# A change to a kernel

A Trainium2 kernel in raw Bass. Each change is traced through the code before it is run; then its result is given, and at the end why.

## The inputs

From the reference program:

~~~python
D_MODEL = 2048
BATCH = 1
SEQ = 512
DEPTH = 1
GLA_HEADS = 4
GLA_DK = 128
GLA_DV = 256
GLA_RANK = 16
GLA_GATE_NORM = 16.0
GLA_CHUNK = 64
SWA_HEADS = 16
SWA_KV_HEADS = 2
SWA_HEAD_DIM = 64
WINDOW = 128
ROPE_THETA = 10000.0
D_FF = 5632
CONV_WIDTH = 3
EPS = 1e-6
NEG_INF = -1e30
GLA_QK_W = GLA_HEADS * GLA_DK
GLA_V_W = GLA_HEADS * GLA_DV
SWA_Q_W = SWA_HEADS * SWA_HEAD_DIM
SWA_KV_W = SWA_KV_HEADS * SWA_HEAD_DIM
MIX_WIDTH = GLA_V_W + SWA_Q_W
IN_SPLITS = (GLA_QK_W, GLA_QK_W, GLA_V_W, GLA_V_W, GLA_RANK, SWA_Q_W, SWA_KV_W, SWA_KV_W)
IN_WIDTH = GLA_QK_W * 2 + GLA_V_W * 2 + GLA_RANK + SWA_Q_W + SWA_KV_W * 2
kernel_name = "hymba_gla_swa_sink_convffn"
_drawn_inputs = setup_inputs
def setup_inputs(seed: int = 0) -> dict:
    key = jax.random.key(seed)
    ks = jax.random.split(key, 18)
    f32 = jnp.float32
    def nrm(k, shape, scale):
        return jax.random.normal(k, shape, dtype=f32) * scale
    x = jax.random.normal(ks[0], (BATCH, SEQ, D_MODEL), dtype=f32)
    offset = jax.random.randint(ks[1], (BATCH, 1), 0, 1024, dtype=jnp.int32)
    positions = offset + jnp.arange(SEQ, dtype=jnp.int32)[None, :]
    return {
        "x": x,
        "positions": positions,
        "attn_norm": 1.0 + nrm(ks[2], (DEPTH, D_MODEL), 0.02),
        "w_in": nrm(ks[3], (DEPTH, D_MODEL, IN_WIDTH), D_MODEL ** -0.5),
        "w_a_up": nrm(ks[4], (DEPTH, GLA_RANK, GLA_QK_W), GLA_RANK ** -0.5),
        "b_a_up": nrm(ks[5], (DEPTH, GLA_QK_W), 0.1),
        "gla_norm": 1.0 + nrm(ks[6], (DEPTH, GLA_DV), 0.02),
        "sinks": nrm(ks[7], (DEPTH, SWA_HEADS), 0.5),
        "w_out": nrm(ks[8], (DEPTH, MIX_WIDTH, D_MODEL), MIX_WIDTH ** -0.5),
        "ffn_norm": 1.0 + nrm(ks[9], (DEPTH, D_MODEL), 0.02),
        "w_gate": nrm(ks[10], (DEPTH, D_MODEL, D_FF), D_MODEL ** -0.5),
        "w_up": nrm(ks[11], (DEPTH, D_MODEL, D_FF), D_MODEL ** -0.5),
        "conv_w": nrm(ks[12], (DEPTH, CONV_WIDTH, D_FF), CONV_WIDTH ** -0.5),
        "conv_b": nrm(ks[13], (DEPTH, D_FF), 0.01),
        "w_down": nrm(ks[14], (DEPTH, D_FF, D_MODEL), D_FF ** -0.5),
        "final_norm": 1.0 + nrm(ks[15], (D_MODEL,), 0.02),
    }
def setup_inputs(seed=0):
    import zlib
    import numpy as np
    out = dict(_drawn_inputs(seed))
    spreads = {}
    factors = {'attn_norm': 3.042,
     'b_a_up': 2.957,
     'gla_norm': 6.344,
     'sinks': 64.0,
     'ffn_norm': 3.981,
     'conv_b': 30.061,
     'final_norm': 7.564}
    for name, (base, spread) in spreads.items():
        noise = np.random.default_rng([zlib.crc32(name.encode()), seed]).standard_normal(out[name].shape)
        drawn = base * np.exp(spread * noise) if base else spread * noise
        out[name] = __import__('jax').numpy.asarray(drawn.astype(out[name].dtype))
    for name, factor in factors.items():
        out[name] = (out[name] * factor).astype(out[name].dtype)
    return out
~~~

## The kernel

This version passes the check below. Parts that the changes do not touch are left out, as marked.

~~~python
from contextlib import ExitStack
import numpy as np
import concourse.bass as bass
from concourse import mybir
F32 = mybir.dt.float32
F32R = mybir.dt.float32r
I32 = mybir.dt.int32
U32 = mybir.dt.uint32
ALU = mybir.AluOpType
ACT = mybir.ActivationFunctionType
AX = mybir.AxisListType
P = 128
SEQ, DM = 512, 2048
TT = SEQ // P
KT = DM // P
NW = 512
QC = 4
GH, DK, DV, RANK, CH = 4, 128, 256, 16, 64
NCH = SEQ // CH
SH, KVH, HD, WIN = 16, 2, 64, 128
THETA, EPS, NEG = 10000.0, 1e-6, -1e30
DFF = 5632
FB = DFF // NW
FT = DFF // P
C_GQ, C_GK, C_GV, C_GG = 0, 512, 1024, 2048
C_GA = 3072
C_SQ = C_GA + RANK
C_SK = C_SQ + SH * HD
SMALL = RANK + 2 * KVH * HD
Q_KQ = 4
Q_REST = Q_KQ + 8
Q_OUT = 36
Q_FFN = Q_OUT + 16
Q_LOOP = Q_FFN + 8
Q_LAST = Q_LOOP + 12 * (FB - 1)
Q_END = Q_LAST + 4
LAST = ((0, 2), (1, 2), (0, 3), (1, 3), (2, 2), (2, 3), (3, 2), (3, 3))
S_PREP = 64
S_GLA = 72
S_KROPE = 84
S_QROPE = (97, 113)
S_SWA = 106
UNITS = KVH * TT * 4
R_ATTN, R_FFN, R_GN, R_BA, R_ALL = 0, 16, 32, 34, 38
TWO_PI = 6.283185307179586
# ... lines 46 to 48 left out
MAGIC = 12582912.0
PI_IN = 3.1415925
Y_ACT = 768
def unit_of(u):
    return u // 16, (u % 16) // 4, 4 * (u // 16) + u % 4
def loaded(q):
    return 16 * (q // 2 + 1) + 32 * min(q // 2 + 1, 2)
def build(nc, x, positions, attn_norm, w_in, w_a_up, b_a_up, gla_norm, sinks, w_out, ffn_norm,
# ... lines 57 to 59 left out
    def place(name, shape, dt=F32, at=None):
        size = 4 * int(np.prod(shape[1:]))
        off = top[0] if at is None else at
        if at is None:
            top[0] += (size + 31) // 32 * 32
        return nc.alloc_sbuf_tensor_at(name, shape, dt, offset=off), off
    raw, _ = place("raw", [P, 2, QC * NW])
    whi, _ = place("whi", [P, 2, QC * NW], F32R)
    wlo, _ = place("wlo", [P, 2, QC * NW], F32R)
    ahi, _ = place("actT_hi", [P, KT, SEQ], F32R)
    alo, _ = place("actT_lo", [P, KT, SEQ], F32R)
# ... lines 71 to 111 left out
    S, _ = place("S", [P, 2, DV])
    sT, _ = place("sT", [P, 2, P])
    on, _ = place("on", [P, 2, DV])
# ... lines 115 to 130 left out
    psA = ctx.enter_context(nc.psum_tensor("psA", [P, 4, 512], F32))
    psB = ctx.enter_context(nc.psum_tensor("psB", [P, 4, 512], F32))
    ps = (psA, psB)
    def sem(name):
        return ctx.enter_context(nc.semaphore(name))
    raw_loaded = [sem(f"raw_loaded{i}") for i in range(2)]
    hi_done, lo_done = sem("hi_done"), sem("lo_done")
    quad_used = sem("quad_used")
    x_loaded = [sem(f"x_loaded{n}") for n in range(4)]
# ... lines 140 to 178 left out
    def pf_after(G):
        return 3 + 4 * G
    def quad(t, slot, width=NW):
        return t[:, slot, 0:QC * width].rearrange("p (c n) -> p c n", c=QC)
    def proj_full(eng, G, f):
        if f < 3:
            before = 0 if isinstance(G, int) and G == 0 else 3 * G - 1
            eng.wait_ge(proj_done, before + f + 1)
        else:
            eng.wait_ge(quad_used, 4 * G + 4)
    def bank_full(eng, g, f, q_last):
        if f < 3:
            eng.wait_ge(bank_done, 3 * g + f + 1)
        else:
            eng.wait_ge(quad_used, q_last + 1)
    block = ctx.enter_context(nc.Block())
    @block.sync
    def _(sp):
        def load(q, src, slot, first=False):
            sp.lower_ap_dma(src)
            if not first:
                sp.wait_ge(lo_done, q - 1)
            sp.dma_start(quad(raw, slot), src).then_inc(raw_loaded[slot], 16)
        def load_narrow(q):
            if q >= 2:
                sp.wait_ge(lo_done, q - 1)
            dst = quad(raw, q % 2, SMALL)
            rows = w_in_r[:, QC * q:QC * q + QC, :]
            for to, col, n in ((0, C_SK, P), (P, C_GA, RANK), (P + RANK, C_SK + P, P)):
                sp.dma_start(dst[:, :, to:to + n], rows[:, :, col:col + n]).then_inc(raw_loaded[q % 2], 16)
# ... lines 209 to 226 left out
        for n, (col, _) in enumerate(groups):
            for j in range(4):
                load(Q_REST + 4 * n + j, w_in_r[:, QC * j:QC * j + QC, col:col + NW], j % 2)
        with sp.Fori(0, 4) as n:
            for j in range(4):
                kt = (8 + QC * j) % KT
                load(Q_OUT + 4 * n + j, w_out_r[:, kt:kt + QC, bass.ts(n, NW)], j % 2)
        for m, w in enumerate((w_gate_r, w_up_r)):
            for j in range(4):
# ... lines 236 to 252 left out
    def _(pool):
        steps = [0]
        def step(ins):
            steps[0] += 1
            ins.then_inc(pool_step, 1)
            pool.wait_ge(pool_step, steps[0])
# ... lines 259 to 279 left out
        def inverse_root(n, val, res):
            pool.wait_ge(ms_ready, n + 1)
            pool.tensor_tensor(res, val, mhalf[:, 0:1], ALU.pow).then_inc(rstd_ready, 1)
        for t in range(TT):
            inverse_root(t, ms[:, t:t + 1], rstd[:, t:t + 1])
        def swa_q_lo(u):
            _, n, tile = unit_of(u)
            pool.wait_ge(q_hi, u + 1)
            for e in range(2):
                rows, other = slice(HD * e, HD * e + HD), slice(HD * (1 - e), HD * (1 - e) + HD)
                ins = pool.tensor_tensor(qs[other, u % 3, e, :], sq[rows, tile, P * n:P * n + P],
                                        qs[rows, u % 3, e, :].bitcast(F32), ALU.subtract)
            ins.then_inc(q_lo, 1)
        for n in range(GH * TT):
# ... lines 294 to 303 left out
        def scale_silu(b):
            for j in range(4):
                pool.wait_ge(silu_done, 4 * b + j + 1)
                pool.tensor_tensor(sg[:, j, :], sg[:, j, :], rB[:, :], ALU.mult).then_inc(silu_scaled, 1)
# ... lines 308 to 311 left out
        pool.wait_ge(gain_loaded, 16)
        def gain(t, n, count):
            pool.wait_ge(sq_sum, count)
            col = slice(NW * n, NW * n + NW)
            pool.tensor_tensor(hres[:, t, col], hres[:, t, col], fgain[:, col], ALU.mult).then_inc(hg_ready, 1)
        for n in range(2):
# ... lines 318 to 325 left out
    def _(act):
        def split_hi(q, slot, n=QC * NW, used=True):
            act.wait_ge(raw_loaded[slot], loaded(q) if isinstance(q, int) else 8 * (q - slot) + 80)
            if used:
                act.wait_ge(quad_used, q - 1)
            act.activation(whi[:, slot, 0:n], raw[:, slot, 0:n], ACT.Copy).then_inc(hi_done, 1)
        def square_sum(t, n, count, j):
            if not isinstance(count, int) or count >= 2:
                act.wait_ge(sq_sum, count - 1)
            act.activation(junk[:, j, :], hres[:, t, NW * n:NW * n + NW], ACT.Square,
                           accum_out=ss[:, t, n:n + 1]).then_inc(sq_sum, 1)
        def u_split_hi(r, ft):
            act.wait_ge(u_turned, KT * r + ft + 1)
            act.activation(ahi[:, (ft, (8 + ft) % KT)[r], :], psB[:, ft % 4, :], ACT.Copy,
                           scale=pc[:, (R_ATTN, R_FFN)[r] + ft:(R_ATTN, R_FFN)[r] + ft + 1]).then_inc(u_hi, 1)
# ... lines 341 to 375 left out
        def gla_square(m):
            act.wait_ge(o_done, m + 1)
            if m >= 2:
                act.wait_ge(o_turned, m - 1)
                act.wait_ge(o_ms, m - 1)
            act.activation(on[:, m % 2, :], psB[:, 2, 0:DV], ACT.Square, accum_out=g_ss[:, m % 2:m % 2 + 1]).then_inc(o_sq, 1)
        def gla_norm_out(m):
            act.wait_ge(o_rstd, m + 1)
            act.activation(on[:, m % 2, :], psB[:, 2, 0:DV], ACT.Copy, scale=g_rs[:, m % 2:m % 2 + 1]).then_inc(o_norm, 1)
        def swa_k_hi():
            act.wait_ge(k_ready, 1)
            act.wait_ge(o_done, GH * TT)
            act.activation(kk_hi[:, :, :], kdup[:, :, :], ACT.Copy).then_inc(k_hi, 1)
        def swa_q_hi(u):
            _, n, tile = unit_of(u)
            act.wait_ge(q_ready, tile + 1)
            if u >= 3:
                act.wait_ge(sc_done, u - 2)
            for e in range(2):
                rows = slice(HD * e, HD * e + HD)
                ins = act.activation(qs[rows, u % 3, e, :], sq[rows, tile, P * n:P * n + P], ACT.Copy)
            ins.then_inc(q_hi, 1)
        def swa_exp(u):
            w = unit_of(u)[1] > 0
            c0 = 0 if w else WIN
            act.wait_ge(negm, u + 1)
            for e in range(2):
                act.activation(prob[:, u % 3, e, c0:], prob[:, u % 3, e, c0:], ACT.Exp,
                               bias=s_small[:, u % 3, 1, e:e + 1], scale=HD ** -0.5,
                               accum_out=s_small[:, u % 3, 3, e:e + 1]).then_inc(p_exp, 1)
            act.wait_ge(sinkm, u + 1)
            act.activation(s_small[:, u % 3, 2, :], s_small[:, u % 3, 2, :], ACT.Exp).then_inc(sink_exp, 1)
        def swa_pT(u):
            a = 0 if unit_of(u)[1] else 2
            act.wait_ge(p_turned, u + 1)
            if u >= 2:
                act.wait_ge(pv_done, u - 1)
            act.activation(pT[:, u % 2, a:, :], psB[:, 2, :].rearrange("p (a q) -> p a q", q=P)[:, a:, :], ACT.Copy)\
               .then_inc(pT_ready, 1)
        def swa_out(u):
            _, n, tile = unit_of(u)
            act.wait_ge(pv_done, u + 1)
            act.activation(sq[:, tile, P * n:P * n + P], psB[:, 3, 0:P], ACT.Copy)\
               .then_inc(so_ready, 1)
        def extras(s):
            m = s - S_GLA
            if 0 <= m < 8 * GH and m % 2 == 1:
                gla_square(m // 2)
                gla_norm_out(m // 2)
            for h in range(GH):
                if 0 <= s - (S_PREP + 8 * h) < 8:
                    gla_prep(h, s - (S_PREP + 8 * h))
            if s == S_SWA - 2:
                swa_k_hi()
                swa_q_hi(0)
                swa_q_hi(1)
            if 2 <= s - S_SWA + 2 < UNITS:
                swa_q_hi(s - S_SWA + 2)
            if 0 <= s - S_SWA - 2 < UNITS:
                swa_pT(s - S_SWA - 2)
            if 0 <= s - S_SWA < UNITS:
                swa_exp(s - S_SWA)
            if 0 <= s - S_SWA - 3 < UNITS:
                swa_out(s - S_SWA - 3)
        def gate_silu_part(g):
            for f in range(4 * g, 4 * g + 4):
                act.wait_ge(g_scaled, f + 1)
                act.activation(gsil[:, f % 4, :], gsil[:, f % 4, :], ACT.Silu).then_inc(gate_silu, 1)
# ... lines 444 to 452 left out
        for n, (_, kind) in enumerate(groups):
            for j in range(4):
                q = Q_REST + 4 * n + j
                if Q_REST < q < Q_OUT - 1:
                    split_hi(q + 1, (j + 1) % 2)
                for s in range(4 * q, 4 * q + 4):
                    if s == 4 * Q_REST + 16 * n + 15 and kind == "v":
                        for f in range(4):
                            proj_full(act, 3 + n, f)
                            act.activation(v[:, f, NW * n:NW * n + NW], psA[:, f, :], ACT.Copy, scale=rstd[:, f:f + 1])\
                               .then_inc(proj_free, 1)
                    extras(s)
        split_hi(Q_OUT, 0)
        gate_silu_part(0)
        act.wait_ge(quad_used, Q_OUT)
        act.wait_ge(so_ready, UNITS)
        def mix_tile(m):
            kt = (8 + m) % KT
            if kt >= 8:
                act.activation(ahi[:, kt, :], sq[:, kt - 8, :], ACT.Copy).then_inc(mix_hi, 1)
            else:
                act.wait_ge(gla_mixed, kt + 1)
                act.activation(ahi[:, kt, :].rearrange("p (t c) -> p t c", t=TT), v[:, :, P * kt:P * kt + P], ACT.Copy)\
                   .then_inc(mix_hi, 1)
        for m in range(KT):
            if m == 4:
                gate_silu_part(1)
            mix_tile(m)
            if m % 4 == 3:
                split_hi(Q_OUT + m // 4 + 1, (m // 4 + 1) % 2)
        def h_square(n, t):
            act.wait_ge(bank_free, 4 * n + t + 1)
            act.wait_ge(sq_sum, 16 + 4 * n + t - 1)
            act.activation(junk[:, t % 2, :], hres[:, t, bass.ts(n, NW)], ACT.Square,
                           accum_out=ss[:, t, bass.ds(n, 1)]).then_inc(sq_sum, 1)
        for t in range(TT):
            h_square(0, t)
        with act.Fori(1, 3) as n:
            for j in range(4):
                split_hi(Q_OUT + 1 + 4 * n + j, (j + 1) % 2)
            for t in range(TT):
                h_square(n, t)
        for ft in range(12):
            u_split_hi(1, ft)
            if ft % 3 == 1:
                split_hi(Q_OUT + 13 + ft // 3, (1 + ft // 3) % 2)
        split_hi(Q_FFN + 1, 1)
        for ft in range(12, KT):
            u_split_hi(1, ft)
        for t in range(TT):
            square_sum(t, 3, 28 + t, t % 2)
        for j in range(2, 4):
            split_hi(Q_FFN + j, j % 2)
        def gate_in(b, j, g):
            act.wait_ge(bank_free, 4 * g + j + 1)
            if not isinstance(b, int) or b or j >= 2:
                act.wait_ge(silu_done, 4 * b + j - 1)
            act.activation(conv[:, j % 2, :], gate[:, j % 2, :], ACT.Identity, scale=cw[:, 2, bass.ds(4 * b + j, 1)],
                           bias=cw[:, 3, bass.ds(4 * b + j, 1)]).then_inc(conv_in, 1)
        def gate_silu_out(b, j):
            act.wait_ge(conv_done, 4 * b + j + 1)
            act.activation(sg[:, j, :], conv[:, j % 2, :], ACT.Silu).then_inc(silu_done, 1)
        def gate_evac(b, g, first=False):
            if not first:
                act.wait_ge(h_lo, 4 * b)
            gate_in(b, 0, g)
            for j in range(4):
                if j < 3:
                    gate_in(b, j + 1, g)
                gate_silu_out(b, j)
        def hidden_hi(b, g):
            for j in range(4):
                act.wait_ge(bank_free, 4 * g + j + 1)
                act.activation(hT_hi[:, j, :], sg[:, j, :], ACT.Copy).then_inc(h_hi, 1)
        split_hi(Q_FFN + 4, 0)
        split_hi(Q_FFN + 5, 1)
        gate_evac(0, 4, first=True)
        for j in range(2, 4):
            split_hi(Q_FFN + 4 + j, j % 2)
        split_hi(Q_LOOP, 0)
        with act.Fori(1, FB) as b:
            q0 = Q_LOOP - 12 + 12 * b
            g0 = 6 * b
            split_hi(q0 + 1, 1)
            hidden_hi(b - 1, g0 - 1)
            for j in range(1, 4):
                split_hi(q0 + j + 1, (j + 1) % 2)
            split_hi(q0 + 5, 1)
            gate_evac(b, g0)
            for j in range(5, 12):
                split_hi(q0 + j + 1, (j + 1) % 2)
        hidden_hi(FB - 1, 6 * FB - 1)
        for n in range(4):
            if n < 3:
                split_hi(Q_LAST + n + 1, (n + 1) % 2)
            if 1 <= n < 3:
                for t in range(TT):
                    act.wait_ge(bank_free, 24 * FB + 4 * (n - 1) + t + 1)
                    square_sum(t, n - 1, 32 + 4 * (n - 1) + t, t % 2)
        def y_part(t):
            act.wait_ge(rstd_ready, 2 * TT + t + 1)
            act.wait_ge(hg_ready, 2 * TT + t + 1)
            act.activation(hres[:, t, 0:Y_ACT], hres[:, t, 0:Y_ACT], ACT.Copy, scale=rstd[:, t:t + 1]).then_inc(y_act, 1)
        for k, (t, n) in enumerate(LAST):
            act.wait_ge(bank_free, 24 * FB + 8 + k + 1)
            square_sum(t, n, 40 + k, k % 2)
            if k == 3:
                y_part(0)
            if k >= 3 and n == 3:
                y_part(t)
    @block.vector
    def _(dve):
        setups = [0]
        def step(ins):
            setups[0] += 1
            ins.then_inc(setup_step, 1)
            dve.wait_ge(setup_step, setups[0])
        def split_lo(q, slot, n=QC * NW):
            dve.wait_ge(hi_done, q + 1)
            dve.tensor_tensor(wlo[:, slot, 0:n], raw[:, slot, 0:n], whi[:, slot, 0:n].bitcast(F32), ALU.subtract)\
               .then_inc(lo_done, 1)
        def mean_square(r, t, count, with_diag=True):
            dve.wait_ge(sq_sum, count)
            dve.tensor_reduce(ms[:, t:t + 1], ss[:, t, :], AX.X, ALU.add).then_inc(ms_step, 1)
            dve.wait_ge(ms_step, TT * r + t + 1)
            dve.tensor_scalar(ms[:, t:t + 1], ms[:, t:t + 1], 1.0 / DM, EPS, ALU.mult, ALU.add).then_inc(ms_ready, 1)
        def make_diag(r, t):
            dve.wait_ge(rstd_ready, TT * r + t + 1)
            if r:
                dve.wait_ge(rb_done, r)
            dve.tensor_scalar(diag[:, t, :], ident[:, :], rstd[:, t:t + 1], None, ALU.mult).then_inc(diag_ready, 1)
        def u_split_lo(r, ft):
            g = (R_ATTN, R_FFN)[r] + ft
            dve.wait_ge(u_hi, KT * r + ft + 1)
            to = (ft, (8 + ft) % KT)[r]
            dve.scalar_tensor_tensor(out=alo[:, to, :], in0=psB[:, ft % 4, :], scalar=pc[:, g:g + 1],
                                     in1=ahi[:, to, :].bitcast(F32), op0=ALU.mult, op1=ALU.subtract).then_inc(u_lo, 1)
        def spread_rstd(r):
            dve.wait_ge(rb_done, r + 1)
            dve.tensor_copy(rB[:, :], psB[:, 0, :]).then_inc(rb_ready, 1)
        dve.wait_ge(rows_turned, 3)
        dve.tensor_copy(pc[:, :], psA[:, 0, 0:R_ALL]).then_inc(cols_ready, 1)
        dve.tensor_copy(cw[:, :, :], psA[:, 0, 64:64 + 4 * FT].rearrange("p (a f) -> p a f", a=4)).then_inc(cols_ready, 1)
        dve.wait_ge(cols_ready, 2)
        for ft in range(KT):
            u_split_lo(0, ft)
            if ft == 0:
                split_lo(0, 0, QC * SMALL)
            if ft == 3:
                split_lo(1, 1, QC * SMALL)
            if ft in (8, 12):
                split_lo(ft // 4, ft // 4 % 2, QC * SMALL)
        split_lo(4, 0)
        for t in range(TT):
            mean_square(0, t, 12 + t + 1)
        for t in range(TT):
            make_diag(0, t)
        def gla_prep(h, k):
            kh, qh = kq[:, h, :], kq[:, 4 + h, :]
            if k == 0:
                dve.wait_ge(z_abs, h + 1)
                if h >= 1:
                    dve.wait_ge(e_neg, h)
                dve.tensor_scalar(t2[:, :], psB[:, 0, :], pc[:, R_BA + h:R_BA + h + 1], 0.0, ALU.add, ALU.min).then_inc(z_min, 1)
            if k == 1:
                dve.wait_ge(z_min, h + 1)
                dve.wait_ge(z_ln, h + 1)
                dve.tensor_tensor(t2[:, :], t2[:, :], t1[:, :], ALU.subtract).then_inc(z_la, 1)
                dve.wait_ge(z_la, h + 1)
                dve.tensor_tensor_scan(bc[:, :], keep[:, :], t2[:, :], 0.0, ALU.mult, ALU.add).then_inc(bcum, 1)
            if k == 2:
                dve.wait_ge(bcum, h + 1)
                if h >= 1:
                    dve.wait_ge(kd_turned, h)
                b3 = bc[:, :].rearrange("p (n c) -> p n c", c=CH)
                dve.tensor_tensor(t3[:, :].rearrange("p (n c) -> p n c", c=CH),
                                  b3[:, :, CH - 1:CH].broadcast_to([P, NCH, CH]), b3, ALU.subtract).then_inc(to_last, 1)
            if k == 3:
                dve.wait_ge(e_pos, h + 1)
                dve.scalar_tensor_tensor(out=qh, in0=qh, scalar=DK ** -0.5, in1=t1[:, :], op0=ALU.mult, op1=ALU.mult).then_inc(q_e, 1)
                dve.wait_ge(e_last, h + 1)
                dve.tensor_tensor(t3[:, :], t3[:, :], kh, ALU.mult).then_inc(k_d, 1)
                dve.wait_ge(e_neg, h + 1)
                dve.tensor_tensor(kh, kh, t2[:, :], ALU.mult).then_inc(k_e, 1)
        def gla_scores(m):
            dve.wait_ge(st_done, m + 1)
            if m >= 2:
                dve.wait_ge(gla_mm, m - 1)
            dve.copy_predicated(sT[:, m % 2, :], gla_mask[:, :].bitcast(U32), psB[:, 1, 0:P])\
               .then_inc(st_ready, 1)
        def gla_state(h, n):
            if n == 7:
                return
            kv = psB[:, 3, 0:DV]
            new = S[:, (n + 1) % 2, :]
            dve.wait_ge(kv_done, 7 * h + n + 1)
            if n == 0:
                if h >= 1:
                    dve.wait_ge(o_done, TT * h)
                dve.tensor_copy(new, kv).then_inc(s_ready, 1)
            else:
                dve.wait_ge(e_dec, h + 1)
                dve.wait_ge(s_ready, 7 * h + n)
                dve.scalar_tensor_tensor(out=new, in0=S[:, n % 2, :], scalar=dec[:, h % 2, n:n + 1], in1=kv,
                                         op0=ALU.mult, op1=ALU.add).then_inc(s_ready, 1)
        def gla_ms(m):
            dve.wait_ge(o_sq, m + 1)
            if m >= 2:
                dve.wait_ge(o_rstd, m - 1)
            dve.tensor_scalar(g_ms[:, m % 2:m % 2 + 1], g_ss[:, m % 2:m % 2 + 1], 1.0 / DV, EPS, ALU.mult, ALU.add).then_inc(o_ms, 1)
        def gla_out(m):
            h, c = m // TT, m % TT
            dve.wait_ge(o_turned, m + 1)
            for j in range(2):
                ins = dve.tensor_scalar(v[:, c, DV * h + P * j:DV * h + P * j + P], psB[:, 0, P * j:P * j + P],
                                        pc[:, R_GN + j:R_GN + j + 1], None, ALU.mult)
            ins.then_inc(o_ready, 1)
# ... lines 670 to 683 left out
        def swa_k_lo():
            dve.wait_ge(k_hi, 1)
            dve.tensor_tensor(kk_lo[:, :, :], kdup[:, :, :], kk_hi[:, :, :].bitcast(F32), ALU.subtract).then_inc(k_lo, 1)
        def swa_max(u):
            i, n, tile = unit_of(u)
# ... lines 689 to 697 left out
            dve.wait_ge(mx_done, 2 * u + 2)
            hs = slice(2 * tile, 2 * tile + 2)
            dve.scalar_tensor_tensor(out=k[:, 1, :], in0=k[:, 0, :], scalar=-HD ** -0.5, in1=nsink[:, hs],
                                     op0=ALU.mult, op1=ALU.min).then_inc(negm, 1)
            dve.wait_ge(negm, u + 1)
            dve.tensor_tensor(k[:, 2, :], sink_b[:, hs], k[:, 1, :], ALU.add).then_inc(sinkm, 1)
        def swa_norm(u):
            c0 = 0 if unit_of(u)[1] else WIN
            k = s_small[:, u % 3, :, :]
            dve.wait_ge(p_exp, 2 * u + 2)
            dve.wait_ge(sink_exp, u + 1)
            dve.tensor_tensor(k[:, 3, :], k[:, 3, :], k[:, 2, :], ALU.add).then_inc(den, 1)
            dve.wait_ge(den, u + 1)
            dve.reciprocal(k[:, 4, :], k[:, 3, :]).then_inc(rden, 1)
            dve.wait_ge(rden, u + 1)
            for e in range(2):
                ins = dve.tensor_scalar(prob[:, u % 3, e, c0:], prob[:, u % 3, e, c0:], k[:, 4, e:e + 1], None, ALU.mult)
            ins.then_inc(p_ready, 1)
        def extras(s):
            m = s - S_GLA
            if 0 <= m < 8 * GH:
                gla_state(m // 8, m % 8)
            if -1 <= m < 8 * GH - 1 and m % 2 == 1:
                gla_scores((m + 1) // 2)
            if 0 <= m < 8 * GH and m % 2 == 1:
                gla_ms(m // 2)
            if 0 <= m - 2 < 8 * GH and m % 2 == 1:
                gla_out((m - 2) // 2)
            if 0 <= s - S_SWA < UNITS:
                swa_max(s - S_SWA)
            for h in range(GH):
                if 0 <= s - (S_PREP + 8 * h) < 8:
                    gla_prep(h, s - (S_PREP + 8 * h))
            k = s - S_KROPE
            if k == 0:
                dve.wait_ge(proj_free, 1)
                dve.wait_ge(trig_ready, 2)
                rope(kraw[:, :], 0)
            if k == 1:
                ins = rope(kraw[:, :], 1)
                rope_steps[0] += 1
                ins.then_inc(rope_step, 1)
                dve.wait_ge(rope_step, rope_steps[0])
                for i in range(KVH):
                    for a in range(0, P, HD):
                        ins = dve.tensor_copy(kdup[a:a + HD, i, :], kraw[HD * i:HD * i + HD, :])
                ins.then_inc(k_ready, 1)
            for g in range(2):
                k = s - S_QROPE[g]
                if 0 <= k < 8:
                    f = 4 * g + k // 2
                    if k == 0:
                        dve.wait_ge(proj_free, pf_after(4 + g + 1))
                    if k % 2 == 0:
                        if f:
                            dve.wait_ge(q_ready, f)
                        rope(sq[:, f, :], 0)
                    else:
                        rope(sq[:, f, :], 1).then_inc(q_ready, 1)
        for m in range(2):
            proj_full(dve, 0, (1, 3)[m])
            both = psA[:, 1 + m, 0:2 * (RANK + P)].rearrange("p (t n) -> p t n", t=2)
            r = rstd[:, 2 * m:2 * m + 2].rearrange("p (t o) -> p t o", o=1)
            dve.tensor_tensor(atok[:, 2 * m:2 * m + 2, :], both[:, :, 0:RANK], r.broadcast_to([P, 2, RANK]), ALU.mult).then_inc(a_ready, 1)
            dve.tensor_tensor(sv[:, 2 * m:2 * m + 2, :], both[:, :, RANK:], r.broadcast_to([P, 2, P]), ALU.mult).then_inc(proj_free, 1)
        spread_rstd(0)
        proj_full(dve, 0, 0)
        dve.wait_ge(rb_ready, 1)
        dve.tensor_tensor(kraw[:, :], psA[:, 0, :], rB[:, :], ALU.mult).then_inc(proj_free, 1)
        split_lo(5, 1)
        dve.wait_ge(a_turned, 1)
        dve.tensor_copy(alow[:, :], psB[0:RANK, 1, :]).then_inc(alow_ready, 1)
        dve.wait_ge(small_loaded, 64)
        step(dve.tensor_scalar(ang[:, :], posb[:, :], trig_sb[:, 0:1], None, ALU.mult))
        step(dve.tensor_scalar(turns[:, :], ang[:, :], 1.0 / TWO_PI, MAGIC, ALU.mult, ALU.add))
        step(dve.tensor_scalar(turns[:, :], turns[:, :], -MAGIC, None, ALU.add))
        for part in (TP1, TP2, TP3):
            step(dve.scalar_tensor_tensor(out=ang[:, :], in0=turns[:, :], scalar=-part, in1=ang[:, :],
                                          op0=ALU.mult, op1=ALU.add))
        dve.tensor_scalar(ang[:, :], ang[:, :], PI_IN, -PI_IN, ALU.min, ALU.max).then_inc(sin_in, 1)
        dve.tensor_scalar(nsink[:, :], sink_b[:, :], -1.0, None, ALU.mult).then_inc(trig_ready, 1)
        dve.wait_ge(sin_out, 2)
        step(dve.scalar_tensor_tensor(out=cosT[:, :], in0=cosT[:, :], scalar=-2.0, in1=cosT[:, :],
                                      op0=ALU.mult, op1=ALU.mult))
        dve.tensor_scalar(cosT[:, :], cosT[:, :], 1.0, None, ALU.add).then_inc(trig_ready, 1)
        with dve.Fori(0, 2) as i:
            for j in range(1, 4):
                split_lo(Q_KQ + 1 + 4 * i + j, (j + 1) % 2)
            for f in range(4):
                proj_full(dve, i + 1, f)
                dve.tensor_tensor(kq[:, bass.ds(4 * i + f, 1), :].rearrange("p a s -> p (a s)"), psA[:, f, :], rB[:, :],
                                  ALU.mult).then_inc(proj_free, 1)
            split_lo(Q_KQ + 5 + 4 * i, 1)
        def gate_scale(g, f):
            proj_full(dve, 7 + g, f)
            if g:
                dve.wait_ge(gla_mixed, f + 1)
            else:
                dve.wait_ge(o_turned, GH * TT)
            dve.tensor_tensor(gsil[:, f, :], psA[:, f, :], rB[:, :], ALU.mult).then_inc(g_scaled, 1)
        def mix_gate(f):
            dve.wait_ge(gate_silu, f + 1)
            tile = v[:, :, P * f:P * f + P]
            dve.tensor_tensor(tile, tile, gsil[:, f % 4, :].rearrange("p (t c) -> p t c", t=TT), ALU.mult).then_inc(gla_mixed, 1)
        def evacuate(n, kind, f0, f1):
            for f in range(f0, f1):
                if kind == "sq":
                    proj_full(dve, 3 + n, f)
                    dve.tensor_tensor(sq[:, 4 * (n - 2) + f, :], psA[:, f, :], rB[:, :], ALU.mult).then_inc(proj_free, 1)
                elif n == 4:
                    gate_scale(0, f)
        for n, (_, kind) in enumerate(groups):
            for j in range(4):
                q = Q_REST + 4 * n + j
                for s in range(4 * q, 4 * q + 4):
                    if 0 <= s - S_SWA - 1 < UNITS:
                        swa_norm(s - S_SWA - 1)
                    if s == S_SWA - 1:
                        swa_k_lo()
                    if Q_REST < q < Q_OUT - 1 and s == 4 * q:
                        split_lo(q + 1, (j + 1) % 2)
                    last = s == 4 * Q_REST + 16 * n + 15
                    if last:
                        cut = 3 if s < S_SWA else 2
                        evacuate(n, kind, 0, cut)
                    extras(s)
                    if last:
                        evacuate(n, kind, cut, 4)
        split_lo(Q_OUT, 0)
        for f in range(4):
            mix_gate(f)
        def mix_tile(m):
            kt = (8 + m) % KT
            dve.wait_ge(mix_hi, m + 1)
            if kt >= 8:
                dve.tensor_tensor(alo[:, kt, :], sq[:, kt - 8, :], ahi[:, kt, :].bitcast(F32), ALU.subtract).then_inc(mix_lo, 1)
            else:
                dve.tensor_tensor(alo[:, kt, :].rearrange("p (t c) -> p t c", t=TT), v[:, :, P * kt:P * kt + P],
                                  ahi[:, kt, :].bitcast(F32).rearrange("p (t c) -> p t c", t=TT), ALU.subtract).then_inc(mix_lo, 1)
        mix_tile(0)
        mix_tile(1)
        gate_scale(1, 0)
        gate_scale(1, 1)
        mix_tile(2)
        gate_scale(1, 2)
        gate_scale(1, 3)
        mix_tile(3)
        split_lo(Q_OUT + 1, 1)
        for m in range(4, KT):
            if m < 8:
                mix_gate(m)
            mix_tile(m)
            if m % 4 == 3:
                split_lo(Q_OUT + m // 4 + 1, (m // 4 + 1) % 2)
        def add_h(t, col, g, q_last, b):
            bank_full(dve, g, t, q_last)
            dve.tensor_tensor(hres[:, t, col], hres[:, t, col], ps[b][:, t, :], ALU.add).then_inc(bank_free, 1)
        def add_group(n):
            for t in range(TT):
                dve.wait_ge(x_back[t], 16)
                add_h(t, bass.ts(n, NW), n, Q_OUT + 4 * n + 3, 1)
        add_group(0)
        with dve.Fori(1, 3) as n:
            for j in range(4):
                split_lo(Q_OUT + 1 + 4 * n + j, (j + 1) % 2)
            add_group(n)
        for ft in range(12):
            u_split_lo(1, ft)
            if ft % 3 == 1:
                split_lo(Q_OUT + 13 + ft // 3, (1 + ft // 3) % 2)
        for t in range(TT):
            add_h(t, slice(3 * NW, DM), 3, Q_OUT + 15, 0)
        split_lo(Q_FFN + 1, 1)
        for ft in range(12, KT):
            u_split_lo(1, ft)
        for t in range(TT):
            mean_square(1, t, 16 + 12 + t + 1)
        split_lo(Q_FFN + 2, 0)
        for t in range(TT):
            make_diag(1, t)
        spread_rstd(1)
        split_lo(Q_FFN + 3, 1)
        def gate_evac(b, g, q_last):
            def scale(j):
                bank_full(dve, g, j, q_last)
                if not isinstance(b, int) or j >= 2:
                    dve.wait_ge(conv_done, 4 * b + j - 1)
                dve.tensor_tensor(gate[:, j % 2, :], psA[:, j, :], rB[:, :], ALU.mult).then_inc(bank_free, 1)
            scale(0)
            for j in range(4):
                if j < 3:
                    scale(j + 1)
                tap = bass.ds(4 * b + j, 1)
                dve.wait_ge(conv_in, 4 * b + j + 1)
                dve.scalar_tensor_tensor(out=conv[:, j % 2, 1:], in0=gate[:, j % 2, 0:SEQ - 1], scalar=cw[:, 1, tap],
                                         in1=conv[:, j % 2, 1:], op0=ALU.mult, op1=ALU.add).then_inc(conv_mid, 1)
                dve.wait_ge(conv_mid, 4 * b + j + 1)
                dve.scalar_tensor_tensor(out=conv[:, j % 2, 2:], in0=gate[:, j % 2, 0:SEQ - 2], scalar=cw[:, 0, tap],
                                         in1=conv[:, j % 2, 2:], op0=ALU.mult, op1=ALU.add).then_inc(conv_done, 1)
        def up_evac(b, g, q_last):
            def low(j):
                dve.wait_ge(h_hi, 4 * b + j + 1)
                dve.tensor_tensor(hT_lo[:, j, :], sg[:, j, :], hT_hi[:, j, :].bitcast(F32), ALU.subtract).then_inc(h_lo, 1)
            for j in range(4):
                bank_full(dve, g, j, q_last)
                dve.wait_ge(silu_scaled, 4 * b + j + 1)
                dve.tensor_tensor(sg[:, j, :], sg[:, j, :], psB[:, j, :], ALU.mult).then_inc(bank_free, 1)
                if j >= 1:
                    low(j - 1)
            low(3)
        def down_evac(n, g, q_last, b):
            for t in range(TT):
                add_h(t, slice(NW * n, NW * n + NW), g, q_last, b)
        split_lo(Q_FFN + 4, 0)
        split_lo(Q_FFN + 5, 1)
        gate_evac(0, 4, Q_FFN + 3)
        for j in range(2, 4):
            split_lo(Q_FFN + 4 + j, j % 2)
        split_lo(Q_LOOP, 0)
        with dve.Fori(1, FB) as b:
            q0 = Q_LOOP - 12 + 12 * b
            g0 = 6 * b
            split_lo(q0 + 1, 1)
            up_evac(b - 1, g0 - 1, q0 - 1)
            for j in range(1, 4):
                split_lo(q0 + j + 1, (j + 1) % 2)
            split_lo(q0 + 5, 1)
            gate_evac(b, g0, q0 + 3)
            for n in range(4):
                split_lo(q0 + 6 + n, n % 2)
                down_evac(n, g0 + 1 + n, q0 + 4 + n, 1 - n % 2)
            for j in range(9, 12):
                split_lo(q0 + j + 1, (j + 1) % 2)
        up_evac(FB - 1, 6 * FB - 1, Q_LAST - 1)
        for n in range(4):
            if n < 3:
                split_lo(Q_LAST + n + 1, (n + 1) % 2)
            if n < 2:
                down_evac(n, 6 * FB + n, Q_LAST + n, n % 2)
        def y_part(t):
            dve.wait_ge(rstd_ready, 2 * TT + t + 1)
            dve.wait_ge(hg_ready, 2 * TT + t + 1)
            dve.tensor_scalar(hres[:, t, Y_ACT:3 * NW], hres[:, t, Y_ACT:3 * NW], rstd[:, t:t + 1], None, ALU.mult)\
               .then_inc(y_ready, 1)
            dve.scalar_tensor_tensor(out=hres[:, t, 3 * NW:], in0=hres[:, t, 3 * NW:], scalar=rstd[:, t:t + 1],
                                     in1=fgain[:, 3 * NW:], op0=ALU.mult, op1=ALU.mult).then_inc(y_ready, 1)
        dve.wait_ge(gain_loaded, 16)
        for k, (t, n) in enumerate(LAST):
            col = slice(NW * n, NW * n + NW)
            dve.wait_ge(last_done, k + 1)
            dve.tensor_tensor(hres[:, t, col], hres[:, t, col], ps[n % 2][:, t, :], ALU.add).then_inc(bank_free, 1)
            if k == 3:
                mean_square(2, 0, 40 + k)
            if n == 3 and k >= 3:
                mean_square(2, t, 40 + k + 1)
            if k == 3:
                y_part(0)
            if n == 3 and k >= 3:
                y_part(t)
    @block.tensor
    def _(pe):
        def three(dst, a, b, first, last):
            pe.matmul(dst, a[0], b[0], start=first, stop=False, skip_group_check=True)
            pe.matmul(dst, a[0], b[1], start=False, stop=False, skip_group_check=True)
            return pe.matmul(dst, a[1], b[0], start=False, stop=last, skip_group_check=True)
        def weights(slot, c, a, n, width=NW):
            return tuple(quad(w, slot, width)[:, c, a:a + n] for w in (whi, wlo))
        def acts(k, a=0, n=SEQ):
            return ahi[:, k, a:a + n], alo[:, k, a:a + n]
        def feature_major(bank, slot, c, k, first, last):
            for f in range(4):
                yield f, lambda f=f: three(bank[:, f, :], weights(slot, c, P * f, P), acts(k), first, last)
        def token_major(bank, slot, c, lhs, first, last):
            for t in range(TT):
                yield t, lambda t=t: three(bank[:, t, :], lhs(t), weights(slot, c, 0, NW), first, last)
        def turn_u(r, ft):
            if ft >= 4:
                pe.wait_ge(u_lo, KT * r + ft - 3)
            if r == 0 and ft % 4 == 0:
                pe.wait_ge(x_loaded[ft // 4], 16)
            for t in range(TT):
                ins = pe.transpose(psB[:, ft % 4, P * t:P * t + P], hres[:, t, P * ft:P * ft + P], ident[:, :])
            ins.then_inc(u_turned, 1)
        def spread_rstd(r):
            pe.wait_ge(u_lo, KT * r + KT)
            pe.wait_ge(diag_ready, TT * r + TT)
            for t in range(TT):
                ins = pe.matmul(psB[:, 0, P * t:P * t + P], ones[:, :], diag[:, t, :], start=True, stop=True)
            ins.then_inc(rb_done, 1)
        pe.wait_ge(ident_ready, 2)
# ... lines 988 to 996 left out
        for k in range(KT):
            q, c = k // QC, k % QC
            if c == 0:
                pe.wait_ge(lo_done, q + 1)
            pe.wait_ge(u_lo, k + 1)
            first, last = k == 0, k == KT - 1
# ... lines 1003 to 1005 left out
            for t in range(TT):
                n = (RANK + P) * (t % 2)
                ins = three(psA[:, 1 + t // 2, n:n + RANK + P], acts(k, P * t, P), weights(q % 2, c, P, RANK + P, SMALL),
                            first and t % 2 == 0, last)
                if last and t == 1:
                    ins.then_inc(proj_done, 1)
            if c == QC - 1:
# ... lines 1013 to 1017 left out
        for t in range(TT):
            ins = pe.matmul(psB[0:RANK, 1, P * t:P * t + P], atok[:, t, :], ident[:, :], start=True, stop=True)
        ins.then_inc(a_turned, 1)
        def group(q0, bank, kind, done, free=None, extras=None, ready=None, kts=range(KT)):
            for j in range(4):
                pe.wait_ge(lo_done, q0 + j + 1)
                for c in range(QC):
                    n = QC * j + c
# ... lines 1026 to 1028 left out
                    for f in range(4):
                        if first and free:
                            free(f)
                        if kind == "token":
                            ins = three(bank[:, f, :], acts(k, P * f, P), weights(j % 2, c, 0, NW), first, last)
                        else:
                            ins = three(bank[:, f, :], weights(j % 2, c, P * f, P), acts(k), first, last)
                        if last and f < 3:
                            ins.then_inc(done, 1)
                    if c == QC - 1:
# ... lines 1039 to 1041 left out
        def turns_before(s):
            return max(0, (s - (S_GLA + 3) + 1) // 2)
        def gla_prep(h, k, s):
            if k == 0:
# ... lines 1046 to 1048 left out
                else:
                    pe.wait_ge(kd_ready, h)
                    if turns_before(s):
                        pe.wait_ge(o_ready, turns_before(s))
                pe.matmul(psB[:, 0, :], wau[:, DK * h:DK * h + DK], alow[:, :], start=True, stop=True).then_inc(z_done, 1)
            if k == 4:
                pe.wait_ge(k_d, h + 1)
# ... lines 1056 to 1060 left out
        def gla_scores(m):
            h, c = m // TT, m % TT
            pe.wait_ge(k_e, h + 1)
            pe.wait_ge(q_e, h + 1)
            if m == 0:
                pe.wait_ge(masks_ready, 4)
            if m >= 1:
                pe.wait_ge(st_ready, m)
            pe.matmul(psB[:, 1, 0:P], kq[:, h, P * c:P * c + P], kq[:, 4 + h, P * c:P * c + P],
                      start=True, stop=True).then_inc(st_done, 1)
        def gla_step(h, n):
            c, b, m = n // 2, n % 2, TT * h + n // 2
            vt = v[:, c, DV * h:DV * h + DV]
            o = psB[:, 2, 0:DV]
            if b == 0:
                pe.wait_ge(st_ready, m + 1)
                if m >= 1:
                    pe.wait_ge(o_norm, m)
                ins = pe.matmul(o, sT[:, m % 2, :], vt, start=True, stop=False, skip_group_check=True)
            if n >= 1:
                pe.wait_ge(s_ready, 7 * h + n)
                ins = pe.matmul(o[CH * b:CH * b + CH, :], kq[:, 4 + h, CH * n:CH * n + CH], S[:, n % 2, :],
                                start=False, stop=True, skip_group_check=True)
            if b == 0:
                ins.then_inc(gla_mm, 1)
            else:
                ins.then_inc(o_done, 1)
            if n < 7:
                pe.wait_ge(kd_ready, h + 1)
                if h + n:
                    pe.wait_ge(s_ready, 7 * h + n)
                rows = slice(CH * b, CH * b + CH)
                pe.matmul(psB[:, 3, 0:DV], kdT[rows, h % 2, c, :], v[rows, c, DV * h:DV * h + DV],
                          start=True, stop=True).then_inc(kv_done, 1)
        def gla_turn(m, s):
            pe.wait_ge(o_norm, m + 1)
            pe.wait_ge(z_min, min(GH, (s - S_PREP) // 8 + 1))
            pe.wait_ge(kd_ready, min(GH, (s - S_PREP - 4) // 8 + 1))
            if m >= 1:
                pe.wait_ge(o_ready, m)
            for j in range(2):
                ins = pe.transpose(psB[:, 0, P * j:P * j + P], on[:, m % 2, P * j:P * j + P], ident[:, :])
            ins.then_inc(o_turned, 1)
        def swa_scores(u):
# ... lines 1105 to 1114 left out
            for e in range(2):
                rows = slice(HD * e, HD * e + HD)
                pe.matmul(psB[:, e, c0:256], qs[:, u % 3, e, :], kk_hi[:, i, a:P * n + P],
                          start=True, stop=False, skip_group_check=True)
                ins = pe.matmul(psB[:, e, c0:256], qs[rows, u % 3, e, :], kk_lo[rows, i, a:P * n + P],
                                start=False, stop=True, skip_group_check=True)
            ins.then_inc(sc_done, 1)
        def swa_turn(u):
            a = 0 if unit_of(u)[1] else 1
            pe.wait_ge(p_ready, u + 1)
            if u >= 1:
                pe.wait_ge(pT_ready, u)
            for kt in range(a, 2):
                for e in range(2):
                    ins = pe.transpose(psB[:, 2, P * (2 * kt + e):P * (2 * kt + e) + P], prob[:, u % 3, e, P * kt:P * kt + P],
                                       ident[:, :])
            ins.then_inc(p_turned, 1)
        def swa_pv(u):
            i, n, _ = unit_of(u)
            a = 0 if n else 1
            pe.wait_ge(pT_ready, u + 1)
            if u >= 1:
                pe.wait_ge(so_ready, u)
            for e in range(2):
                for kt in range(a, 2):
                    ins = pe.matmul(psB[HD * e:HD * e + HD, 3, 0:P],
                                    sv[:, n - 1 + kt, HD * i:HD * i + HD], pT[:, u % 2, 2 * kt + e, :],
                                    start=(kt == a), stop=(kt == 1))
            ins.then_inc(pv_done, 1)
        def extras(s):
# ... lines 1145 to 1148 left out
            if 0 <= m < 8 * GH:
                gla_step(m // 8, m % 8)
            if -1 <= m < 8 * GH - 1 and m % 2 == 1:
                gla_scores((m + 1) // 2)
            if 0 <= m - 2 < 8 * GH and m % 2 == 1:
                gla_turn((m - 2) // 2, s)
            u = s - S_SWA
            if 0 <= u < UNITS:
                swa_scores(u)
# ... lines 1158 to 1163 left out
        for n, (_, kind) in enumerate(groups):
            group(Q_REST + 4 * n, psA, "token" if kind == "v" else "feature", proj_done,
                  free=(lambda f: pe.wait_ge(g_scaled, f + 1)) if n == 5 else
                       (lambda f: pe.wait_ge(proj_free, pf_after(1 + n) + f + 1)), extras=extras)
        order = [(8 + n) % KT for n in range(KT)]
        pe.wait_ge(so_ready, UNITS)
        group(Q_OUT, psB, "token", bank_done, ready=lambda k: pe.wait_ge(mix_lo, k + 1), kts=order)
        with pe.Fori(1, 3) as n:
            group(Q_OUT + 4 * n, psB, "token", bank_done, free=lambda f: pe.wait_ge(bank_free, 4 * n + f - 3), kts=order)
        def turn_h(s):
            n = s - 4 * (Q_OUT + 12)
            if n == 0:
                pe.wait_ge(bank_free, 12)
            if n < 12:
                turn_u(1, n)
        pe.wait_ge(g_scaled, 8)
        group(Q_OUT + 12, psA, "token", bank_done, kts=order, extras=turn_h)
        def down(n, q, bank, b, g, free=True):
            pe.wait_ge(lo_done, q + 1)
            for c in range(QC):
                pe.wait_ge(h_lo, 4 * b + c + 1)
                for t in range(TT):
                    if c == 0:
                        pe.wait_ge(bank_free, 4 * (g - 2) + t + 1)
                    ins = three(bank[:, t, :], (hT_hi[:, c, P * t:P * t + P], hT_lo[:, c, P * t:P * t + P]),
                                weights(n % 2, c, 0, NW), c == 0, c == QC - 1)
                    if c == QC - 1 and t < 3:
                        ins.then_inc(bank_done, 1)
            ins.then_inc(quad_used, 1)
        def freed(g):
            return lambda f: pe.wait_ge(bank_free, 4 * (g - 2) + f + 1)
        def last_h(s):
            n = s - 4 * Q_FFN
            if n == 0:
                pe.wait_ge(bank_free, 16)
            if n < 4:
                turn_u(1, 12 + n)
            if n == 9:
                spread_rstd(1)
# ... lines 1203 to 1215 left out
        for k, (t, n) in enumerate(LAST):
            pe.wait_ge(lo_done, Q_LAST + n + 1)
            pe.wait_ge(bank_free, 24 * FB + 4 * (n - 2) + t + 1)
            for c in range(QC):
# ... lines 1220 to 1223 left out
_INS = ["x", "positions", "attn_norm", "w_in", "w_a_up", "b_a_up", "gla_norm", "sinks", "w_out", "ffn_norm",
        "w_gate", "w_up", "conv_w", "conv_b", "w_down", "final_norm"]
def kernel(**inputs):
# ... lines 1227 to 1232 left out
    for name in _INS:
        a = _np.ascontiguousarray(inputs[name])
        arrays[f"in_{name}"] = a
        args.append(nc.dram_tensor(f"in_{name}", a.shape, _mybir.dt.from_np(a.dtype), kind="ExternalInput").ap())
    half = HD // 2
    part = _np.arange(P)
    freq = (THETA ** (-(part % half).astype(_np.float32) / _np.float32(half))).astype(_np.float32)
    sign = _np.where(part % HD < half, 1.0, -1.0).astype(_np.float32)
    arrays["trig"] = _np.ascontiguousarray(_np.stack([freq, sign], axis=1))
    args.append(nc.dram_tensor("trig", (P, 2), _mybir.dt.float32, kind="ExternalInput").ap())
    args.append(nc.dram_tensor("out", (1, SEQ, DM), _mybir.dt.float32, kind="ExternalOutput").ap())
# ... lines 1244 to 1247 left out
~~~

## The check

Each version is built for the chip and then run in the instruction-level simulator with its race detector on. The run must end, and the outputs must be finite and agree with the reference within bounds. A version can fail by a data race, a semaphore race, a deadlock, NaN or inf, wrong values, a read of memory that it has not written, or a refusal by the build. The simulator fills memory that was never written with NaN and refuses most reads of bytes that still belong to an earlier tile.

## Change 1, to the kernel above

~~~diff
--- before.py
+++ after.py
@@ -571,7 +571,13 @@
             dve.wait_ge(hi_done, q + 1)
             dve.tensor_tensor(wlo[:, slot, 0:n], raw[:, slot, 0:n], whi[:, slot, 0:n].bitcast(F32), ALU.subtract)\
                .then_inc(lo_done, 1)
-        def mean_square(r, t, count, with_diag=True):
+        def split_half_lo(q, slot, half):
+            dve.wait_ge(hi_done, q + 1)
+            cols = slice(QC * NW // 2 * half, QC * NW // 2 * (half + 1))
+            ins = dve.tensor_tensor(wlo[:, slot, cols], raw[:, slot, cols], whi[:, slot, cols].bitcast(F32), ALU.subtract)
+            if half:
+                ins.then_inc(lo_done, 1)
+        def mean_square(r, t, count):
             dve.wait_ge(sq_sum, count)
             dve.tensor_reduce(ms[:, t:t + 1], ss[:, t, :], AX.X, ALU.add).then_inc(ms_step, 1)
             dve.wait_ge(ms_step, TT * r + t + 1)
@@ -814,8 +820,11 @@
                         swa_norm(s - S_SWA - 1)
                     if s == S_SWA - 1:
                         swa_k_lo()
-                    if Q_REST < q < Q_OUT - 1 and s == 4 * q:
-                        split_lo(q + 1, (j + 1) % 2)
+                    if Q_REST < q < Q_OUT - 1:
+                        if s < S_SWA - 1 and s == 4 * q:
+                            split_lo(q + 1, (j + 1) % 2)
+                        if s > S_SWA - 1 and s - 4 * q in (1, 2):
+                            split_half_lo(q + 1, (j + 1) % 2, s - 4 * q - 1)
                     last = s == 4 * Q_REST + 16 * n + 15
                     if last:
                         cut = 3 if s < S_SWA else 2
~~~

### Trace

**Step 1. The diff, hunk by hunk.**
- Hunk 1, `split_half_lo`: new DVE helper. It touches `raw`, `whi` and `wlo` over half the columns of one slot, waits on `hi_done`, and increments `lo_done` only for `half` = 1.
- Hunk 1, `mean_square`: the parameter `with_diag=True` is dropped.
- Hunk 2, DVE loop over `groups`: one `split_lo(q + 1, ...)` at `s == 4 * q` becomes two conditions on `s` against `S_SWA - 1`. One calls `split_lo`, the other `split_half_lo`.

**Step 2. `mean_square`.** Its calls are `mean_square(0, t, 12 + t + 1)`, `mean_square(1, t, 16 + 12 + t + 1)`, `mean_square(2, 0, 40 + k)` and `mean_square(2, t, 40 + k + 1)`. None passes a fourth argument, and its body does not use it. Closed.

**Step 3. The half helper alone.** `QC * NW // 2` is 4 * 512 // 2 = 1024. Half 0 takes columns 0 to 1023 and half 1 takes 1024 to 2047, which together are the `QC * NW` = 2048 columns of `split_lo`. The operands are the same two SBUF inputs and one SBUF output on all partitions, with the same `.bitcast(F32)`, so they stay legal.

Only half 1 increments. Half 0 sits before it on the same engine, and the Trainium skill's PSUM page calls the VectorE queue strict FIFO, with an increment firing on the completion of its own instruction. Half 0 therefore runs ahead of the increment that announces both. The intended pair is sound where both halves run exactly once.

**Step 4. Which q takes which branch?** The constants are Q_REST = 12, Q_OUT = 4 + 8 + 24 = 36 and S_SWA = 106, so S_SWA - 1 = 105. The guard `Q_REST < q < Q_OUT - 1` admits q = 13 to 34.
- First trip, q = 13: s runs 52 to 55. At s = 52, `s < S_SWA - 1 and s == 4 * q` holds: `split_lo(14, ...)`. At 53 and 54, s > 105 is false. One increment.
- q = 25: s runs 100 to 103. At 100, `split_lo(26, 0)`. One increment.
- q = 26 (n = 3, j = 2): s runs 104 to 107. At 104, 104 < 105 and 104 == 4 * 26, so `split_lo(27, 1)`. At 105 neither comparison holds. At 106, 106 > 105 and 106 - 104 = 2, which is in `(1, 2)`, so `split_half_lo(27, 1, 1)` runs as well.
- q = 27: s runs 108 to 111. At 109 half 0 of quad 28, at 110 half 1. One increment.
- Last, q = 34: s = 137 and 138 give both halves of quad 35. One increment.

So q = 26 gets the full split and then a second half 1. That half repeats half of the work and adds one more `lo_done`.

**Step 5. The count of `lo_done`.** In the kernel before the change, quad p's split brings `lo_done` to p + 1, since quads 0 to p each give one. `split_lo(27, 1)` at s = 104 therefore brings it to 28. The stray half at s = 106 brings it to 29, though quad 28 has not been split. From there on every value is one too high. No wait is an equality, so the surplus cannot block anything; it only opens waits early. Deadlock is not suggested by this.

**Step 6. Is the stray half's read of `raw` ordered against the loader?** The sync engine's `load(q, ...)` does `sp.wait_ge(lo_done, q - 1)` and then `sp.dma_start(quad(raw, slot), src)`. Quad 29 is n = 4, j = 1, slot 1. Its wait is `lo_done` >= 28, which the full split at s = 104 meets. The DMA may then write `raw[:, 1, :]`.

The stray half at s = 106 reads `raw[:, 1, 1024:2048]`. Its only new wait is `hi_done` >= 28, already met by the full split's own wait. It signals nothing that load 29 waits for, and it does not wait on `raw_loaded`. Between the two DVE instructions lie `swa_norm` (from s = 107 only), the extras of s = 104 and 105, and `swa_k_lo`, whose `k_hi` comes from ACT after `act.wait_ge(o_done, GH * TT)`. None of these makes the DMA wait for the stray read. The DMA write of quad 29 and the DVE read of the same bytes are unordered on every schedule.

**Step 7. Does the surplus expose further accesses?** PE's `group` has `pe.wait_ge(lo_done, q0 + j + 1)`. For quad 28 (q0 = 28, j = 0) that is 29. The stray increment meets it at s = 106, while the writes of `wlo[:, 0, :]` for quad 28 come at s = 109 and 110. PE's matmuls of quad 28 may read that slot meanwhile; some extras waits on PE could hold it back, and those lines are partly left out.

The loader is clearer. Load 30, slot 0, waits `lo_done` >= 29. That is now met before quad 28 is split, so its DMA may write `raw[:, 0, :]` while the halves of quad 28 still read it at s = 109 and 110. ACT's `split_hi(28, 0)` also reads that slot of `raw`. The loader has no printed wait on `hi_done` to cover it. The same early opening repeats for each later quad, into the `Fori` loops.

**Step 8. The stray write of `wlo[:, 1, 1024:2048]`.** PE may read quad 27 once `lo_done` >= 28, met at s = 104. PE reaches quad 27 at s = 108, after SWA extras that may depend on DVE's s = 106 work; `swa_scores` is partly left out, so this pair is left undecided. The finding of step 6 does not need it.

**Step 9. The later timing of the halves.** The halves at s = 4q + 1 and 4q + 2 precede PE's need at s = 4(q + 1), and `split_hi(q + 1)` is issued by ACT ahead of its extras of quad q. No cycle appears in the printed lines.

**Step 10. Weighing.** The two branches overlap at q = 26, because 105 is in the middle of that quad's four steps: s = 104 takes the full split and s = 106 takes half 1 again. First met, and certain, is the unordered pair on `raw` slot 1: the DMA of quad 29 against the stray half's read. Next come the accesses let through by `lo_done` running one high. Wrong values could follow from the same mixing, but the race detector should meet the unordered access first. The increments of `lo_done` all come from DVE in queue order, so a semaphore race is less likely. The forecast is a data race.

Verdict before the run: it fails with a data race (chance of passing: 3 in 100).

### Result

The version failed with a data race.

~~~text
RaceCondition: Single-core race (core 0)
READ(raw_49) without proper synchronization with prior op WRITE(raw_49) that updates raw_loaded1 to 304, but this READ only waited on raw_loaded1 >= 288. The prior op is SDMA packets on HWDGE queue of SP (qSPDynamicHW) engines 0,1,2,3,4,5,6,7,8,9,10,11,12,13,14,15 (#49 on engine 0).
Prior Instruction I-219 :  SP DMACopy wait:S[lo_done]>=28 out=[dt.float32@raw_49_set+2048:[[4096, 128], [512, 4], [1, 512]]] in=[dt.float32@in_w_in_set+2238464:[[4368, 128], [559104, 4], [1, 512]]] queue=qSPDynamicHW mode=Copy oob_is_err=True cce_op=AluOpType.bypass single_packet=False ant_dge_precooked=True  update:S[raw_loaded1]+=16
Current Instruction I-2607 : DVE TensorTensor wait:S[hi_done]>=28 out=[dt.float32r@wlo_51_set+3072:[[4096, 128], [1, 1024]]] in=[dt.float32@raw_49_set+3072:[[4096, 128], [1, 1024]], dt.float32@whi_50_set+3072:[[4096, 128], [1, 1024]]] op=AluOpType.subtract  update:S[lo_done]++1
~~~

## Trying a fix

Steps 4 and 6 found this. I-219, quad 29's load of `raw` slot 1, starts at `lo_done` >= 28; I-2607 is the stray `split_half_lo(27, 1, 1)`, with `hi_done` >= 28, element offset 1024 in the slot and an extra increment. The branch must depend on the quad, not the step.

~~~diff
--- before.py
+++ after.py
@@ -824,5 +824,5 @@
                         if s < S_SWA - 1 and s == 4 * q:
                             split_lo(q + 1, (j + 1) % 2)
-                        if s > S_SWA - 1 and s - 4 * q in (1, 2):
+                        if 4 * q > S_SWA - 1 and s - 4 * q in (1, 2):
                             split_half_lo(q + 1, (j + 1) % 2, s - 4 * q - 1)
                     last = s == 4 * Q_REST + 16 * n + 15
~~~

Since 4 * 26 = 104, q = 26 keeps only the full split; q = 27 to 34 take exactly two halves and one increment. Quad p again ends with `lo_done` = p + 1, so loads and matmuls stop opening early. The halves still precede PE's step 4(q + 1), and `hi_done` still covers slot reuse. The remaining risk is a wait cycle through left-out SWA lines from the later placement, which looks small. Chance of passing: 93 in 100.

The patched version passed the check.

The pass confirms that one form of the split per quad closes the race; the patched version was not run on a chip. The patch cures the fault and adds no waits. It removes only the stray second half of quad 27, which keeps its full split at s = 104. "The branch must depend on the quad, not the step" is too strong: `s > S_SWA + 1` would also skip s = 106 and keep the later halves.

## Why change 1 failed

The deciding rule, from the code and the message, is that a quad's `lo_done` increment must follow its last read of `raw`, because `sp.wait_ge(lo_done, q - 1)` frees the slot. `loaded(27)` = 288 covers the old data only; `loaded(29)` = 304 is the new. Before the change, one `split_lo` per quad was the last reader and carried the increment. A chip is exposed too: nothing orders the DMA after the stray read. Damage on silicon was not measured.

The trace in hindsight. Steps 4 and 6 decided it, and what they conclude holds. One side remark in step 6 is false: "Between the two DVE instructions lie `swa_norm` (from s = 107 only)". The stray half runs at s = 106, before the first `swa_norm`, so that call does not lie between; the conclusion stands.

The surplus `lo_done` of steps 5 and 7 follows from the code, but no run shows its later pairs. The patched version does not have it, since q = 26 increments once. Step 8's doubt over `wlo` rests on left-out lines and stays unsettled by the message, though the stray write is gone from the patched version.

To carry over. When one guarded call per loop trip is split into two guarded forms, run the trip that contains the threshold and count that exactly one form runs and signals once. A read after the releasing increment is open to the next load, unless another wait holds that load back until the read is done.
